# A change to a kernel

A Trainium2 kernel in raw Bass. Each change is traced through the code before it is run; then its result is given, and at the end why.

## The inputs

From the reference program:

~~~python
D_MODEL = 1024
BATCH = 1
SEQ = 1024
DEPTH = 1
D_MIX = D_MODEL
ROPE_THETA = 500000.0
Q_BLOCK = 128
NSA_HEADS = 8
NSA_KV_GROUPS = 2
NSA_HPG = NSA_HEADS // NSA_KV_GROUPS
NSA_HEAD_DIM = 64
NSA_ROPE_DIM = NSA_HEAD_DIM // 4
CMP_BLOCK = 32
CMP_STRIDE = 16
CMP_HIDDEN = 4 * NSA_HEAD_DIM
SLC_BLOCK = 64
SLC_TOPK = 16
WINDOW = 512
FORCE_SCORE = 1e9
MLA_HEADS = 8
MLA_NOPE_DIM = 64
MLA_ROPE_DIM = 32
MLA_V_DIM = 64
MLA_Q_RANK = 384
MLA_KV_RANK = 256
D_FF = 2816
ALPHA = (2.0 * DEPTH) ** 0.25
BETA = (8.0 * DEPTH) ** -0.25
N_MOD = 9
EPS = 1e-5
NSA_Q = NSA_HEADS * NSA_HEAD_DIM
NSA_KV = NSA_KV_GROUPS * NSA_HEAD_DIM
NSA_GATE = 3 * NSA_HEADS
IN_SIZES = [NSA_Q] + [NSA_KV] * 6 + [NSA_GATE, MLA_Q_RANK, MLA_KV_RANK, MLA_ROPE_DIM]
D_IN = sum(IN_SIZES)
kernel_name = "hymba_nsa_mla_macaron_deepnorm_adaln"
_drawn_inputs = setup_inputs
def setup_inputs(seed: int = 0) -> dict:
    key = jax.random.key(seed)
    ks = jax.random.split(key, 24)
    n = lambda k, shape, s: jax.random.normal(k, shape, jnp.float32) * s
    L = DEPTH
    return {
        "x": n(ks[0], (BATCH, SEQ, D_MODEL), 1.0),
        "c": n(ks[1], (BATCH, D_MODEL), 1.0),
        "w_ada": n(ks[2], (L, D_MODEL, N_MOD * D_MODEL), 0.25 * D_MODEL ** -0.5),
        "b_ada": n(ks[3], (L, N_MOD * D_MODEL), 0.01),
        "ln_g": 1.0 + n(ks[4], (L, 3, D_MODEL), 0.02),
        "ln_b": n(ks[5], (L, 3, D_MODEL), 0.02),
        "ffn1_wg": n(ks[6], (L, D_MODEL, D_FF), D_MODEL ** -0.5),
        "ffn1_wu": n(ks[7], (L, D_MODEL, D_FF), D_MODEL ** -0.5),
        "ffn1_wd": n(ks[8], (L, D_FF, D_MODEL), BETA * D_FF ** -0.5),
        "w_in": n(ks[9], (L, D_MODEL, D_IN), D_MODEL ** -0.5),
        "cmp_k_pos": n(ks[10], (L, CMP_BLOCK, NSA_HEAD_DIM), 0.02),
        "cmp_k_w1": n(ks[11], (L, CMP_BLOCK * NSA_HEAD_DIM, CMP_HIDDEN), (CMP_BLOCK * NSA_HEAD_DIM) ** -0.5),
        "cmp_k_w2": n(ks[12], (L, CMP_HIDDEN, NSA_HEAD_DIM), CMP_HIDDEN ** -0.5),
        "cmp_v_pos": n(ks[13], (L, CMP_BLOCK, NSA_HEAD_DIM), 0.02),
        "cmp_v_w1": n(ks[14], (L, CMP_BLOCK * NSA_HEAD_DIM, CMP_HIDDEN), (CMP_BLOCK * NSA_HEAD_DIM) ** -0.5),
        "cmp_v_w2": n(ks[15], (L, CMP_HIDDEN, NSA_HEAD_DIM), CMP_HIDDEN ** -0.5),
        "mla_q_norm": 1.0 + n(ks[16], (L, MLA_Q_RANK), 0.02),
        "mla_kv_norm": 1.0 + n(ks[17], (L, MLA_KV_RANK), 0.02),
        "mla_w_uq": n(ks[18], (L, MLA_Q_RANK, MLA_HEADS * (MLA_NOPE_DIM + MLA_ROPE_DIM)), MLA_Q_RANK ** -0.5),
        "mla_w_ukv": n(ks[19], (L, MLA_KV_RANK, MLA_HEADS * (MLA_NOPE_DIM + MLA_V_DIM)), MLA_KV_RANK ** -0.5),
        "w_out": n(ks[20], (L, D_MIX, D_MODEL), BETA * D_MIX ** -0.5),
        "ffn2_wg": n(ks[21], (L, D_MODEL, D_FF), D_MODEL ** -0.5),
        "ffn2_wu": n(ks[22], (L, D_MODEL, D_FF), D_MODEL ** -0.5),
        "ffn2_wd": n(ks[23], (L, D_FF, D_MODEL), BETA * D_FF ** -0.5),
    }
def setup_inputs(seed=0):
    import zlib
    import numpy as np
    out = dict(_drawn_inputs(seed))
    spreads = {}
    factors = {'b_ada': 7.767,
     'cmp_k_pos': 50.813,
     'cmp_k_w1': 3.713,
     'cmp_k_w2': 3.694,
     'cmp_v_pos': 64.0,
     'mla_q_norm': 8.0,
     'mla_kv_norm': 8.0}
    for name, (base, spread) in spreads.items():
        noise = np.random.default_rng([zlib.crc32(name.encode()), seed]).standard_normal(out[name].shape)
        drawn = base * np.exp(spread * noise) if base else spread * noise
        out[name] = __import__('jax').numpy.asarray(drawn.astype(out[name].dtype))
    for name, factor in factors.items():
        out[name] = (out[name] * factor).astype(out[name].dtype)
    return out
~~~

## The kernel

This version passes the check below. Parts that the changes do not touch are left out, as marked.

~~~python
from contextlib import ExitStack
import concourse.bass as bass
from concourse import mybir
F32 = mybir.dt.float32
F32R = mybir.dt.float32r
ALU = mybir.AluOpType
ACT = mybir.ActivationFunctionType
AX = mybir.AxisListType.X
P = 128
HALF = 512
T = 1024
D = 1024
# ... lines 13 to 15 left out
FC = D_FF // P
# ... lines 17 to 24 left out
HPG = HEADS // GROUPS
# ... lines 26 to 131 left out
class Residual:
# ... lines 133 to 142 left out
    def grow(self, dve, x_sb, i):
        x = x_sb[:, i, :]
        if self.norm_rows is None:
            dve.tensor_scalar(x, x, ALPHA, None, ALU.mult).then_inc(self.ticks, 1)
# ... lines 147 to 149 left out
        dve.scalar_tensor_tensor(out=x, in0=x, scalar=ALPHA, in1=self.gain[:, :], op0=ALU.mult, op1=ALU.mult).then_inc(self.ticks, 1)
        dve.wait_ge(self.ticks, 2 * i + 1)
        dve.scalar_tensor_tensor(out=x, in0=self.offset[:, :], scalar=ALPHA, in1=x, op0=ALU.mult, op1=ALU.add).then_inc(self.ticks, 1)
    def ends(self, i):
        return i + 1 if self.norm_rows is None else 2 * i + 2
class Normalise:
    def __init__(self, s, x_sb, name=""):
        self.x_sb = x_sb
        self.stats = s.sb(name + "stats", [P, TT, 2, 6])
        self.mv = s.sb(name + "mv", [P, TT, 2])
        self.std = s.sb(name + "std", [P, TT])
        self.rstd = s.sb(name + "rstd", [P, TT])
        self.minus_mean = s.sb(name + "minus_mean", [P, TT])
        self.eps = s.sb(name + "eps", [P, 1])
        self.eps_set, self.halved, self.known = s.sem(name + "eps_set"), s.sem(name + "halved"), s.sem(name + "known")
        self.rooted, self.inverted, self.factored = (s.sem(name + x) for x in ("rooted", "inverted", "factored"))
        self.normed = s.sem(name + "normed")
    def set_eps(self, dve):
        dve.memset(self.eps[:, :], EPS).then_inc(self.eps_set, 1)
    def begin(self, dve):
        self.set_eps(dve)
        self.statistics(dve, 0)
    def statistics(self, dve, i):
        for h in range(2):
            dve.bn_stats(self.stats[:, i, h, :], self.x_sb[:, i, h * HALF:(h + 1) * HALF]).then_inc(self.halved, 1)
        dve.wait_ge(self.halved, 2 * (i + 1))
        dve.bn_aggr(self.mv[:, i, :], self.stats[:, i, :, :].rearrange("p h s -> p (h s)")).then_inc(self.known, 1)
    def factor(self, dve, i):
        if i + 1 < TT:
            self.statistics(dve, i + 1)
        self.invert(dve, i)
    def invert(self, dve, i):
        dve.wait_ge(self.rooted, i + 1)
        dve.reciprocal(self.rstd[:, i:i + 1], self.std[:, i:i + 1]).then_inc(self.inverted, 1)
        dve.wait_ge(self.inverted, i + 1)
        dve.scalar_tensor_tensor(out=self.minus_mean[:, i:i + 1], in0=self.mv[:, i, 0:1], scalar=-1.0,
                                 in1=self.rstd[:, i:i + 1], op0=ALU.mult, op1=ALU.mult).then_inc(self.factored, 1)
    def root(self, act, i):
        if i == 0:
            act.wait_ge(self.eps_set, 1)
        act.wait_ge(self.known, i + 1)
        act.activation(self.std[:, i:i + 1], self.mv[:, i, 1:2], ACT.Sqrt, bias=self.eps[:, 0:1]).then_inc(self.rooted, 1)
    def apply(self, act, i):
        if i + 1 < TT:
            self.root(act, i + 1)
        self.normalise(act, i)
    def normalise(self, act, i):
        act.wait_ge(self.factored, i + 1)
        x = self.x_sb[:, i, :]
        act.activation(x, x, ACT.Identity, scale=self.rstd[:, i:i + 1], bias=self.minus_mean[:, i:i + 1]).then_inc(self.normed, 1)
KC = DC // 2
BLEND = ("a11", "s2", "s3", "s1", "a12", "a22", "s4")
WEIGHTS = ("b11", "t2", "t3", "t1", "b21", "t4", "b22")
PRODUCTS = tuple(zip(BLEND, WEIGHTS, (0, 1, 2, 3, 0, 2, 3), (False,) * 4 + (True,) * 3))
PAIRS = FC // 2
P1, P7, P5, P6, P4, P2, P3 = range(7)
QUAD = (0, 1, 1, 0, 0, 1, 1)
JOINS = (False, False, False, True, True, False, False)
LAG = 3
STEP = [(P1, j) for j in range(LAG)]
for j in range(PAIRS):
    STEP += [(P7, j)] + [(P1, j + LAG)] * (j + LAG < PAIRS)
STEP += [(p, j) for p in (P5, P6, P4, P2, P3) for j in range(PAIRS)]
AT = {step: n for n, step in enumerate(STEP)}
STEPS = len(STEP)
RING, SLOTS, LANES = 5, 7, 4
LAST_STEPS = range(STEPS - RING, STEPS)
SPLITS = tuple(2 if p in (P4, P3) else 1 for p, _ in STEP)
COPY_AT, PACE = 4, 7
BACK_FROM, GROW_FROM, ROWS_AT = AT[P5, 4], AT[P5, 8], AT[P4, 0]
COPIES = ((AT[P7, PAIRS - 1] + COPY_AT, P7), (AT[P5, 6], P1), (AT[P5, PAIRS - 1] + COPY_AT, P5))
LAST_AT = (AT[P2, 7], AT[P2, 10], AT[P3, 2], AT[P3, 5])
def cut_no(n):
    return sum(SPLITS[:n + 1])
def parts_of(n):
    return (slice(0, HALF), slice(HALF, D)) if SPLITS[n] == 2 else (slice(0, D),)
def slot_no(n):
    return n
def step_of(q):
    return STEP[q]
def landed(q):
    return sum(32 if step_of(at)[0] in (P1, P4, P2) else 16 for at in range(q % SLOTS, q + 1, SLOTS))
def blends_done(p, j):
# ... lines 233 to 242 stand in the diff
OPEN_HALVES = ((0, 0), (1, 0), (0, 1), (1, 1))
TURN_AFTER = (4, 4, 5, 5, 5, 6, 6, 6)
PLACE = {"g0": 0, "u0": 1, "g1": 2, "u1": 3}
def plain_list(text):
    return tuple((int(x[0]), x[1:3], int(x[3])) for x in text.split())
class ByRows:
    opening = plain_list("0g00 0u00 1g00 1u00 0g01 0u01 1g01 0g10 0u10 1g10 1u10 1u01 0g11 0u11 1g11 1u11")
    quarters = (0, 1, 2, 3)
    slots = ("t1", "b11", "b21", "t4", "t2", "t3", "b22")
    blends = ("a22", "s2", "s1", "s3", "s4", "a11", "a12")
    free = {2: 4 * KC, 3: 4 * KC, 6: 4 * KC, 7: 4 * KC}
    ring = (2, 3, 6, 7)
    def bank(self, m):
        return self.ring[m % 4]
    def placed_by(self, m):
        return max(0, m - 3)
class ByRowsSeam(ByRows):
    def bank(self, m):
        return self.ring[m % 2] if m < 2 * KC else self.ring[m % 4]
    def placed_by(self, m):
        return max(0, m - 1) if m < 2 * KC + 2 else max(2 * KC, m - 3)
class ByColumns:
    opening = plain_list("0g00 0u00 0g10 0u10 1g10 1u10 1g00 1u00 0g01 0u01 1g01 1u01 0g11 0u11 1g11 1u11")
    quarters = (0, 2, 1, 3)
    slots = WEIGHTS
    blends = ("a22", "s2", "s1", "s3", "a11", "s4", "a12")
    early_ring, late_ring = (4, 5, 3, 6), (4, 5)
    free = {3: 2 * KC, 6: 2 * KC, 4: 4 * KC, 5: 4 * KC}
    def bank(self, m):
        return self.early_ring[m % 4] if m < 2 * KC else self.late_ring[m % 2]
    def placed_by(self, m):
        return max(0, m - 3) if m < 2 * KC else max(2 * KC, m - 1)
def mixed_no(f, n):
    return 5 * (f - 2) + n + 1
def mixed_all(f):
    return 5 * (f - 1)
def split_all(f):
    return len(PLAIN) + len(WEIGHTS) * (f - 1)
def made_all(f):
    return 4 * len(PLAIN) + len(PRODUCTS) * (f - 1)
def half_made(f, half):
    if f < 2:
        return OPEN_HALVES.index((f, half)) + 1
    return 2 * f + (1 if half else 2)
class SplitFfn:
    def __init__(self, nc, s, stage, wg, wu, wd, h_dram, ident, plan):
        self.nc, self.h_dram, self.ident, self.plan = nc, h_dram, ident, plan
        self.src = {"g": wg[0].rearrange("(c p) n -> p c n", p=P), "u": wu[0].rearrange("(c p) n -> p c n", p=P)}
        self.src_d = wd[0].rearrange("(f p) n -> f p n", p=P)
        self.banks = s.ps("banks", [P, 8, HALF])
        self.raw = {k: s.sb(f"raw_{k}", [P, DC, P]) for k in "gu"}
        with Scope(nc, stage + "A0") as a:
            self.under_temps = a.sb("under_t", [P, 4, HALF], F32R)
        with Scope(nc, stage + "A") as a:
            self.temps = a.sb("t", [P, 4, HALF])
            self.b_hi, self.b_lo = {}, {}
            for w in self.plan.slots:
                self.b_hi[w] = a.sb(f"{w}_hi", [P, HALF], F32R)
                self.b_lo[w] = a.sb(f"{w}_lo", [P, HALF], F32R)
            self.u2, self.c12, self.c21, self.silu_1 = (a.sb(n, [P, HALF]) for n in ("u2", "c12", "c21", "silu_1"))
            self.u3 = a.sb("u3", [P, 2, HALF])
        with Scope(nc, stage + "B") as b:
            self.d_hi, self.d_lo = [], []
            for m in range(3):
                self.d_hi.append(b.sb(f"d_hi{m}", [P, D], F32R))
                self.d_lo.append(b.sb(f"d_lo{m}", [P, D], F32R))
            self.gain_rows = b.sb("gain_rows", [P, D])
            self.offset_rows = b.sb("offset_rows", [P, D])
            self.p1 = b.sb("p1", [P, 4, HALF])
            self.p5 = b.sb("p5", [P, 4, HALF])
        with Scope(nc, stage + "R", side="right") as r:
            r.sb("x_home", [P, TT, D])
            for m in range(3, RING):
                self.d_hi.append(r.sb(f"d_hi{m}", [P, D], F32R))
                self.d_lo.append(r.sb(f"d_lo{m}", [P, D], F32R))
            self.pair = r.sb("pair", [P, PAIRS, D])
            self.u2_y = r.sb("u2_y", [P, 4, HALF])
            self.spare = r.sb("spare", [P, D])
            self.p7 = r.sb("p7", [P, 4, HALF])
# ... lines 322 to 342 left out
        self.taken, self.gated, self.drained = s.sem("taken"), s.sem("gated"), s.sem("drained")
        self.x_back = [s.sem(f"x_back{i}") for i in range(TT)]
        self.rows_in, self.grown = s.sem("rows_in"), s.sem("grown")
    def product_no(self, f, weight):
        return made_all(f - 1) + [p[1] for p in PRODUCTS].index(weight) + 1
    def plain_no(self, f, what, d):
        return self.plan.opening.index((f, what, d)) + 1
# ... lines 350 to 404 left out
    def split_plain(self, eng, f, w):
        eng.wait_ge(self.rounded, 4 * f + PLAIN.index(w) + 1)
# ... lines 407 to 409 left out
    def split_weight(self, dve, f, w):
        dve.wait_ge(self.rounded, 4 + split_all(f - 1) + WEIGHTS.index(w) + 1)
# ... lines 412 to 433 left out
    def quarter_placed(self, blk, k):
        return KC * self.plan.quarters.index(blk) + k + 1
# ... lines 436 to 455 left out
    def make_s1(self, dve, uf, k):
# ... lines 457 to 459 left out
        dve.tensor_tensor(uf[:, 2, k, :], uf[:, 2, k, :], uf[:, 3, k, :], ALU.add).then_inc(self.s_made["s1"], 1)
# ... lines 461 to 472 left out
    def product(self, pe, f, w):
        a, _, bank, joins = next(p for p in PRODUCTS if p[1] == w)
        pe.wait_ge(self.split, split_all(f - 1) + WEIGHTS.index(w) + 1)
# ... lines 476 to 498 left out
    def plain_product(self, pe, f, what, d):
        t = int(what[1])
        w = {"g": ("b11", "b21"), "u": ("b12", "b22")}[what[0]][d]
        bank, a, slot = 4 * f + PLACE[what], f"a{t + 1}{d + 1}", SLOT[f, w]
        pe.wait_ge(self.split if f else self.first_split, PLAIN.index(w) + 1)
# ... lines 504 to 516 left out
    def keep_p1(self, act, f):
# ... lines 518 to 520 left out
        act.activation(self.u2[:, :], self.banks[:, 4 * (f % 2), :], ACT.Copy).then_inc(self.copied, 1)
    def mix(self, dve, f, n):
        bank = self.banks[:, 4 * (f % 2) + (1, 2, 3, 2, 3)[n], :]
        u2, u3 = self.u2[:, :], self.u3[:, f % 2, :]
        out, base = ((u2, u2), (u3, u2), (u3, u3), (self.c21[:, :], u2), (self.c12[:, :], u2))[n]
# ... lines 526 to 538 left out
        if n == 4:
            dve.scalar_tensor_tensor(out=out, in0=base, scalar=-1.0, in1=bank, op0=ALU.mult, op1=ALU.subtract).then_inc(self.mixed, 1)
        else:
            dve.tensor_tensor(out, base, bank, ALU.add).then_inc(self.mixed, 1)
# ... lines 543 to 557 left out
    def plain_hidden(self, dve, f, t):
# ... lines 559 to 564 left out
        out, gate = ((self.c12[:, :], self.silu_1[:, :]), (self.u3[:, f, :], self.c21[:, :]))[t]
        bank = self.banks[:, 4 * f + PLACE[f"u{t}"], :]
        if t == 0:
            dve.scalar_tensor_tensor(out=out, in0=bank, scalar=-1.0, in1=gate, op0=ALU.mult, op1=ALU.mult).then_inc(self.h_made, 1)
        else:
            dve.tensor_tensor(out, bank, gate, ALU.mult).then_inc(self.h_made, 1)
    def hidden(self, pool, f, n):
        if n == 0:
            pool.wait_ge(self.silu_done, 2 * f + 2)
            u3 = self.u3[:, f % 2, :]
            pool.tensor_tensor(u3, u3, self.c21[:, :], ALU.mult).then_inc(self.h_made, 1)
        else:
            pool.wait_ge(self.mixed, mixed_no(f, 4))
            pool.wait_ge(self.silu_done, 2 * f + 1)
            pool.tensor_tensor(self.c12[:, :], self.c12[:, :], self.silu_1[:, :], ALU.mult).then_inc(self.h_made, 1)
# ... lines 580 to 589 left out
    def slot_vacant(self, sp, q):
# ... lines 591 to 593 left out
        if p in (P5, P6, P4):
            sp.wait_ge(self.t_done, blends_done(p, j))
        if p not in (P5, P6):
            sp.wait_ge(self.d_split, cut_no(AT[p, j]))
    def fill(self, sp, n):
# ... lines 599 to 605 left out
        if p in (P1, P5, P4, P2):
            f, row = {P1: (0, 0), P5: (1, 1), P4: (1, 1), P2: (1, 0)}[p]
# ... lines 608 to 611 left out
        f, e = {P1: (0, 0), P7: (1, 1), P6: (1, 1), P4: (1, 0), P2: (1, 0), P3: (1, 1)}[p]
        sp.dma_start(w, self.weight_at(2 * j + f, e)).then_inc(done, 16)
    def fill_ahead(self, sp, n):
        if n >= LAG and (n - LAG) % 2 == 0 and (n - LAG) // 2 < PAIRS:
# ... lines 616 to 624 left out
    def sum_no(self, p, j):
        return {P6: 0, P3: PAIRS}[p] + j
    def add_hidden(self, pool, p, j):
# ... lines 628 to 631 left out
        if p == P6:
            pool.wait_ge(self.d_split, cut_no(AT[P5, j]))
        else:
            pool.wait_ge(self.d_split, cut_no(AT[P6, j]))
        f, row = {P6: (0, 0), P3: (1, 0)}[p]
        pool.wait_ge(self.h_out, 32 * (2 * j + f + 1))
        pool.dma_start(self.pair[:, j, 0:HALF], self.hidden_at(2 * j + f, row), accum_op=ALU.add).then_inc(done, 16)
# ... lines 639 to 641 left out
    def blend(self, dve, n):
        p, j = STEP[n]
        if p not in (P7, P5, P6, P4):
# ... lines 645 to 647 left out
        if p == P7:
            first = self.slot(AT[P1, j])
            dve.wait_ge(self.pair_in[j % LANES], 32 * (j // LANES + 1))
            dve.tensor_tensor(w, w, t, ALU.subtract).then_inc(self.t_done, 1)
            self.slot_landed(dve, AT[P1, j])
            dve.tensor_tensor(self.slot(n)[:, 0:HALF], first[:, 0:HALF], self.pair[:, j, 0:HALF], ALU.add).then_inc(self.t_done, 1)
            dve.wait_ge(self.t_done, 3 * j + 1)
            dve.tensor_tensor(t, t, first[:, HALF:D], ALU.subtract).then_inc(self.t_done, 1)
        elif p == P5:
            s = self.pair[:, j, 0:HALF]
            dve.wait_ge(self.t_done, 3 * j + 3)
            dve.tensor_tensor(s, s, self.slot(n)[:, 0:HALF], ALU.add).then_inc(self.t_done, 1)
        elif p == P6:
            dve.wait_ge(self.d_split, cut_no(AT[P5, j]))
            dve.tensor_tensor(t, t, w, ALU.subtract).then_inc(self.t_done, 1)
        else:
            dve.wait_ge(self.d_split, cut_no(AT[P6, j]))
            dve.scalar_tensor_tensor(out=t, in0=t, scalar=-1.0, in1=w, op0=ALU.mult, op1=ALU.subtract).then_inc(self.t_done, 1)
    def operand(self, n, part):
        p, j = STEP[n]
        if p in (P5, P6) or (p == P4 and part.start) or (p == P3 and not part.start):
            return self.pair[:, j, part]
        return self.slot(n)[:, part]
    def operand_ready(self, act, n):
        p, j = STEP[n]
        if p in (P1, P4, P2, P3):
            self.slot_landed(act, n)
        if p in (P6, P3):
            self.hidden_added(act, p, j)
        if p in (P7, P5, P6, P4):
# ... lines 678 to 690 left out
    def split_step(self, dve, n):
        m, parts = n % RING, parts_of(n)
        for at, part in enumerate(parts):
            dve.wait_ge(self.d_rounded, cut_no(n) - len(parts) + at + 1)
            dve.tensor_tensor(self.d_lo[m][:, part], self.operand(n, part), self.d_hi[m][:, part].bitcast(F32),
                              ALU.subtract).then_inc(self.d_split, 1)
    def bank_ready(self, pe, p, i):
        if p == P1 and i == 0:
            pe.wait_ge(self.mixed, mixed_all(FC - 2))
            pe.wait_ge(self.silu_done, 2 * (FC - 1))
            pe.wait_ge(self.gate_in, self.gate_count)
        if p == P7 and i == 0:
            pe.wait_ge(self.mixed, mixed_all(FC - 1))
            pe.wait_ge(self.silu_done, 2 * FC - 1)
        if p in (P5, P6, P2):
            pe.wait_ge(self.kept, {P5: 0, P6: 4, P2: 8}[p] + i + 1)
        if p in (P4, P3):
            pe.wait_ge(self.taken, TAKEN[{P4: P6, P3: P2}[p]] + i + 1)
    def multiply(self, pe, n, i):
        p, j = STEP[n]
        hi, lo = self.d_hi[n % RING], self.d_lo[n % RING]
        rows = slice(i * P, (i + 1) * P)
        for at, (h, w) in enumerate(((hi, hi), (hi, lo), (lo, hi))):
            last = pe.matmul(self.banks[:, 4 * QUAD[p] + i, :], h[:, rows], w[:, HALF:D], start=(j == 0 and at == 0 and not JOINS[p]),
                             stop=(j == PAIRS - 1 and at == 2), skip_group_check=True)
        return last
    def step(self, pe, n):
        p, j = STEP[n]
        pe.wait_ge(self.d_split, cut_no(n))
        for i in range(4):
            if j == 0:
                self.bank_ready(pe, p, i)
            last = self.multiply(pe, n, i)
            if j == PAIRS - 1:
                last.then_inc(self.y_done, 1)
        if j < PAIRS - 1:
            last.then_inc(self.stepped, 1)
    def last_steps(self, pe):
        for i in range(4):
            for n in LAST_STEPS:
                if i == 0:
                    pe.wait_ge(self.d_split, cut_no(n))
                last = self.multiply(pe, n, i)
            last.then_inc(self.y_done, 1)
    def step_over(self, eng, n):
        p, j = STEP[n]
        if j == PAIRS - 1:
            eng.wait_ge(self.y_done, 4 * (p + 1))
        else:
            eng.wait_ge(self.stepped, sum(at < PAIRS - 1 for _, at in STEP[:n + 1]))
    def keep(self, act, n):
        for at, p in COPIES:
            if n != at:
                continue
            if p == P1:
                act.wait_ge(self.h_out, 32 * FC)
            for i in range(4):
                act.wait_ge(self.y_done, 4 * p + i + 1)
                act.activation((self.p1, self.p7, self.p5)[p][:, i, :], self.banks[:, 4 * QUAD[p] + i, :], ACT.Copy).then_inc(self.kept, 1)
    def take(self, dve, p, i):
        p1, p5, p7, u2 = (at[:, i, :] for at in (self.p1, self.p5, self.p7, self.u2_y))
        if p == C22:
            dve.wait_ge(self.taken, TAKEN[P6] + i + 1)
            dve.wait_ge(self.kept, i + 1)
            dve.tensor_tensor(p5, u2, p7, ALU.add).then_inc(self.taken, 1)
            return
        bank = self.banks[:, 4 * QUAD[p] + i, :]
        dve.wait_ge(self.y_done, 4 * p + i + 1)
        if p == P6:
            dve.wait_ge(self.kept, 8 + i + 1)
            dve.tensor_tensor(u2, bank, p5, ALU.subtract).then_inc(self.taken, 1)
        elif p == P4:
            dve.wait_ge(self.taken, TAKEN[C22] + i + 1)
            dve.tensor_tensor(p7, bank, p7, ALU.add).then_inc(self.taken, 1)
        elif p == P2:
# ... lines 766 to 778 stand in the diff
                dve.wait_ge(self.grown, self.grown_by)
# ... lines 780 to 788 stand in the diff
            self.split_step(dve, n)
        if n == LAG - 1:
            self.blend(dve, LAG)
        if n + 2 > LAG and n + 2 < STEPS:
            self.blend(dve, n + 2)
        for p in (P6, P4, P2):
            first = AT[p, PAIRS - 1] + COPY_AT
            if n == first:
                for i in range(4):
                    self.take(dve, p, i)
            if p != P6 and first < n <= first + 4:
                self.settle(dve, p, n - first - 1)
            if p == P6 and n in range(first + 1, first + 9, 2):
# ... lines 802 to 807 stand in the diff
        norm_rows, c_col = begin.sb("norm_rows", [8 * DC, P]), begin.sb("c_col", [P, DC])
    final = Normalise(s, x_sb, "last_")
    s.sb("last_base", [P, 48])
    ffn = SplitFfn(nc, s, "ffn1", *weights, h_dram, ident, ByColumns())
    ffn.x_sb, ffn.gate, ffn.h_raw, ffn.gate_count, ffn.grown_by = x_sb, gate, h_raw, 1, TT
    ffn.slots = [ffn.raw[k][:, :, :].rearrange("p c n -> p (c n)") for k in "gu"] + [h_raw[:, :, :].rearrange("p a n -> p (a n)")]
    ffn.slots += [ffn.spare[:, :], ffn.gain_rows[:, :], ffn.offset_rows[:, :], part_late[:, 0, :]]
    b_cols = cols[:, 6 * DC:8 * DC]
    ps = ffn.banks[:, 0, :]
    sums = [ffn.banks[:, at, 0:EARLY * KC] for at in (0, ByColumns.late_ring[0])]
    c_in, rows_in, x_in, table_in = s.sem("c_in"), s.sem("norm_in"), [s.sem(f"x_in{m}") for m in range(4)], s.sem("table_in")
    w_in = [[s.sem(f"w_in{h}_{k}") for k in range(DC)] for h in range(2)]
    filled, silu_ready, rows_turned, cols_out = s.sem("filled"), s.sem("silu_ready"), s.sem("rows_turned"), s.sem("cols_out")
    early, summed, modulated = s.sem("early"), s.sem("summed"), s.sem("modulated")
    zeroed, weighed, gate_summed = s.sem("zeroed"), s.sem("weighed"), s.sem("gate_summed")
    bias_in = [s.sem(f"bias_in{v}") for v in range(LATE)]
    ada_in = [s.sem(f"ada_in{m}") for m in range(2)]
    count = LATE * DC
    columns = ffn.banks[:, 0, 0:2 * DC].rearrange("p (v c) -> p v c", v=2)
    cols_summed, columns_out = s.sem("cols_summed"), s.sem("columns_out")
    w_src = w_ada[0].rearrange("(p k) n -> p k n", k=DC)
    w_early = w_src[:, :, 0:EARLY * D].rearrange("p k (v n) -> p k v n", v=EARLY)
    x_src = x[0].rearrange("(i p) d -> p i d", p=P)
    b_src = b_ada.rearrange("l (v n) -> l v n", n=D)
    block = s.block()
    @block.sync
    def _(sp):
        sp.dma_start(c_col[:, :], c.rearrange("b (p k) -> (b p) k", k=DC)).then_inc(c_in, 16)
        for at, rows in ((0, ln_g[0].rearrange("n (c p) -> (n c) p", p=P)), (3 * DC, ln_b[0].rearrange("n (c p) -> (n c) p", p=P)),
                         (6 * DC, b_ada[:, 0:EARLY * D].rearrange("l (n p) -> (l n) p", p=P))):
            sp.dma_start(norm_rows[at:at + rows.shape[0], :], rows).then_inc(rows_in, 16)
        for h in range(2):
            for k in range(DC):
                sp.dma_start(early_w[:, h, k, :, :], w_early[:, k, :, h * HALF:(h + 1) * HALF]).then_inc(w_in[h][k], 16)
                if h == 1 and k == 4:
                    ffn.load_next(sp, 0)
            for t in range(2):
                tiles, cols_of = slice(4 * t, 4 * t + 4), slice(h * HALF, (h + 1) * HALF)
                sp.dma_start(x_early[:, tiles, cols_of], x_src[:, tiles, cols_of]).then_inc(x_in[2 * h + t], 16)
                if h == 0 and t == 0:
                    ffn.load(sp, 0)
        sp.dma_start(table[:, :, :], rope_table.rearrange("(i p) d -> p i d", p=P)).then_inc(table_in, 16)
        sp.wait_ge(table_in, 16)
        for f in range(1, FC):
            if f + 1 < FC:
                ffn.load_next(sp, f)
            ffn.store_hidden(sp, f - 1)
            if f <= LATE:
                sp.wait_ge(zeroed, f)
                sp.dma_start(part_late[0:1, f - 1, :], b_src[:, EARLY + f - 1, :]).then_inc(bias_in[f - 1], 16)
        sp.wait_ge(weighed, count)
        for n in range(LAG):
            ffn.fill(sp, n)
        sp.wait_ge(ffn.made, made_all(FC - 1))
        for n in range(LAG, STEPS):
            ffn.fill_ahead(sp, n)
            if n == LAG + 4:
                ffn.store_hidden(sp, FC - 1)
            if BACK_FROM <= n < BACK_FROM + TT:
                i = n - BACK_FROM
                sp.wait_ge(ffn.d_split, cut_no(n - PACE))
                sp.dma_start(x_sb[:, i, :], x_src[:, i, :]).then_inc(ffn.x_back[i], 16)
    @block.gpsimd
    def _(pool):
        def bring(n):
            if n < count:
                v, k = divmod(n, DC)
                if n >= 2:
                    pool.wait_ge(weighed, n - 1)
                pool.dma_start(ada[:, n % 2, :], w_src[:, k, (EARLY + v) * D:(EARLY + v + 1) * D]).then_inc(ada_in[n % 2], 16)
        pool.memset(ones[:, :], 1.0)
        pool.memset(ident[:, :], 0.0).then_inc(filled, 1)
        pool.wait_ge(filled, 1)
        pool.affine_select(out=ident[:, :], in_=ident[:, :], compare_op=ALU.not_equal, fill=1.0, base=0, pattern=[[-1, P]],
                           channel_multiplier=1).then_inc(filled, 1)
        ffn.mix_weights(pool, 2)
# ... lines 884 to 899 left out
        for p in (P6, P3):
            for j in range(PAIRS):
                ffn.add_hidden(pool, p, j)
    @block.scalar
    def _(act):
# ... lines 905 to 943 left out
        for f in range(2, FC):
# ... lines 945 to 949 left out
            else:
                act.wait_ge(gate_summed, 1)
                act.activation(gate[:, :], ffn.banks[:, 1:3, :].rearrange("p a n -> p (a n)"), ACT.Copy, scale=0.5,
# ... lines 953 to 959 left out
        for n in range(1, STEPS):
# ... lines 961 to 966 left out
            if n - 1 in LAST_AT:
                final.root(act, LAST_AT.index(n - 1))
            if n - 3 in LAST_AT:
                final.normalise(act, LAST_AT.index(n - 3))
# ... lines 971 to 978 left out
    def _(dve):
        def weigh_early(h, k):
            dve.wait_ge(w_in[h][k], 16)
            part = early_part[:, h, :, :]
            if k == 0:
                dve.tensor_scalar(part, early_w[:, h, k, :, :], silu_c[:, k:k + 1], None, ALU.mult).then_inc(early, 1)
            else:
                dve.wait_ge(early, DC * h + k)
                dve.scalar_tensor_tensor(out=part, in0=early_w[:, h, k, :, :], scalar=silu_c[:, k:k + 1], in1=part, op0=ALU.mult,
                                         op1=ALU.add).then_inc(early, 1)
        def modulate(h):
            dve.wait_ge(summed, h + 1)
            for v, place in enumerate((shift, scale)):
                at = slice(v * DC + h * KC, v * DC + (h + 1) * KC)
                dve.tensor_tensor(place[:, h * KC:(h + 1) * KC], sums[h][:, v * KC:(v + 1) * KC], b_cols[:, at],
                                  ALU.add).then_inc(modulated, 1)
        def weigh(n):
            if n < count:
# ... lines 997 to 1002 left out
                dve.scalar_tensor_tensor(out=part_late[:, v, :], in0=ada[:, n % 2, :], scalar=silu_c[:, k:k + 1],
                                         in1=part_late[:, v, :], op0=ALU.mult, op1=ALU.add).then_inc(weighed, 1)
        dve.wait_ge(silu_ready, 1)
        dve.wait_ge(cols_out, 1)
        dve.tensor_scalar(b_cols[:, DC:2 * DC], b_cols[:, DC:2 * DC], 1.0, None, ALU.add).then_inc(cols_out, 1)
# ... lines 1008 to 1082 left out
        for n in range(1, STEPS):
            ffn.down(dve, n)
            if n in LAST_AT:
                i = LAST_AT.index(n)
                dve.wait_ge(ffn.drained, WEIGHED[P4] + i + 1)
                final.statistics(dve, i)
            if n - 2 in LAST_AT:
                final.invert(dve, LAST_AT.index(n - 2))
        for i in range(TT // 2, TT):
            dve.wait_ge(ffn.drained, WEIGHED[P2] + i - TT // 2 + 1)
            half_statistics(i, 0)
        for i in range(TT // 2, TT):
            ffn.take(dve, P3, i - TT // 2)
            ffn.settle(dve, P3, i - TT // 2)
            dve.wait_ge(ffn.drained, WEIGHED[P3] + i - TT // 2 + 1)
# ... lines 1098 to 1102 left out
    def _(pe):
# ... lines 1104 to 1145 left out
        pe.wait_ge(ffn.taken, TAKEN[P4] + 4)
        column_sums(pe, ones, part_late, (1, 2), columns, cols_summed)
def feed_forward_last(nc, weights, h_dram, x_rows, gate_dram, norm_rows, ident, x_early, x_sb, uf, gate, h_raw, rest, n, norm_cols, shift,
# ... lines 1149 to 1155 left out
    ffn.x_sb, ffn.gate, ffn.h_raw, ffn.gate_count, ffn.grown_by = x_sb, gate, h_raw, 16, 0
# ... lines 1157 to 1170 left out
    def _(sp):
# ... lines 1172 to 1179 left out
        for f in range(1, FC):
            if f + 1 < FC:
                ffn.load_next(sp, f)
            if f == 2:
                ffn.blended(sp)
                sp.dma_start(gate[:, :], gate_dram.to_broadcast([P, D])).then_inc(ffn.gate_in, 16)
# ... lines 1186 to 1189 left out
            if f in FETCH_AT:
                i = FETCH_AT.index(f)
# ... lines 1192 to 1194 left out
            if f - 2 in FETCH_AT:
                i = FETCH_AT.index(f - 2)
# ... lines 1197 to 1203 left out
        for n in range(LAG, STEPS):
# ... lines 1205 to 1211 left out
            if n - AT[P2, 0] in range(0, 2 * SHARED, 2):
                i = (n - AT[P2, 0]) // 2
# ... lines 1214 to 1227 left out
    def _(pool):
# ... lines 1229 to 1232 left out
        for f in range(2, FC):
# ... lines 1234 to 1238 left out
            if f - 1 in FETCH_AT:
                i = FETCH_AT.index(f - 1)
# ... lines 1241 to 1243 left out
                pool.tensor_tensor(passing(i), passing(i), g_row[:, :], ALU.mult).then_inc(gain_applied, 1)
                pool.wait_ge(gain_applied, i + 1)
                pool.tensor_tensor(passing(i), passing(i), b_row[:, :], ALU.add).then_inc(offset_added, 1)
        ffn.hidden(pool, FC - 1, 1)
        for j in range(PAIRS):
            ffn.add_hidden(pool, P6, j)
        for j in range(PAIRS):
            ffn.add_hidden(pool, P3, j)
        pool.wait_ge(out_in, 32)
        pool.wait_ge(based, 16 * SHARED)
        for i in range(TT // 2):
            pool.wait_ge(scaled, i + 1)
            pool.dma_start(out_dram[0, i * P:(i + 1) * P, :], x_sb[:, i, :], accum_op=ALU.add).then_inc(stored_first, 16)
        for i in range(TT // 2, SHARED):
            pool.wait_ge(final.normed, i + 1)
            pool.dma_start(out_dram[0, i * P:(i + 1) * P, :], x_sb[:, i, :], accum_op=ALU.add).then_inc(stored_first, 16)
    @block.scalar
    def _(act):
# ... lines 1262 to 1328 left out
        for n in range(1, STEPS):
            ffn.round_step(act, n)
            ffn.keep(act, n)
            if n - 1 in LAST_AT:
                final.root(act, LAST_AT.index(n - 1))
            if n - 3 in LAST_AT:
                final.normalise(act, LAST_AT.index(n - 3))
# ... lines 1336 to 1342 left out
    def _(dve):
        def scale_tile(i):
            dve.wait_ge(final.normed, i + 1)
            dve.tensor_tensor(x_sb[:, i, :], x_sb[:, i, :], g_row[:, :], ALU.mult).then_inc(scaled, 1)
# ... lines 1347 to 1354 left out
        dve.tensor_tensor(gain[:, :], norm_cols[:, 0, n, :], scale, ALU.mult).then_inc(folded, 1)
        dve.tensor_tensor(offset[:, :], norm_cols[:, 1, n, :], scale, ALU.mult).then_inc(offset_scaled, 1)
        dve.wait_ge(offset_scaled, 1)
        dve.tensor_tensor(offset[:, :], offset[:, :], shift, ALU.add).then_inc(folded, 1)
        for i in range(TT // 2):
            mix.take(dve, 1, i)
            dve.wait_ge(mix.taken, TT + i + 1)
# ... lines 1362 to 1370 left out
        for i in range(TT // 2, TT):
            mix.take(dve, 1, i)
            dve.wait_ge(mix.taken, TT + i + 1)
# ... lines 1374 to 1427 left out
        for m in range(1, STEPS):
            ffn.down(dve, m)
            if m in LAST_AT:
                i = LAST_AT.index(m)
                dve.wait_ge(ffn.drained, WEIGHED[P4] + i + 1)
                final.statistics(dve, i)
            if m - 2 in LAST_AT:
                final.invert(dve, LAST_AT.index(m - 2))
            if m - 5 in LAST_AT:
                if m - 5 == LAST_AT[0]:
                    dve.wait_ge(out_in, 32)
                scale_tile(LAST_AT.index(m - 5))
        for i in range(TT // 2, TT):
            dve.wait_ge(ffn.drained, WEIGHED[P2] + i - TT // 2 + 1)
            half_statistics(i, 0)
        for i in range(TT // 2, TT):
            x = x_sb[:, i, :]
            ffn.take(dve, P3, i - TT // 2)
            ffn.settle(dve, P3, i - TT // 2)
            dve.wait_ge(ffn.drained, WEIGHED[P3] + i - TT // 2 + 1)
# ... lines 1448 to 1451 left out
            dve.scalar_tensor_tensor(out=x, in0=x, scalar=final.mv[:, i, 0:1], in1=g_row[:, :], op0=ALU.subtract,
                                     op1=ALU.mult).then_inc(centred, 1)
# ... lines 1454 to 1459 left out
            for half in ([slice(0, D)] if i < TT - 1 else [slice(0, HALF), slice(HALF, D)]):
                dve.scalar_tensor_tensor(out=x[:, half], in0=x[:, half], scalar=final.rstd[:, i:i + 1], in1=b_row[:, half],
                                         op0=ALU.mult, op1=ALU.add).then_inc(finished, 1)
    @block.tensor
    def _(pe):
# ... lines 1465 to 1472 left out
        pe.wait_ge(mix.taken, 2 * TT)
# ... lines 1474 to 1487 left out
class Chunks:
    SLOTS = 4
    def __init__(self, s, w_dram, width, gate_dram=None, begun=False, places=None):
# ... lines 1491 to 1494 left out
        if gate_dram is not None:
            self.gate = places[1] if places else s.sb("gate", [P, w_dram.shape[1]])
# ... lines 1497 to 1509 left out
    def ahead(self, sp):
        if self.gate_dram is not None:
            sp.dma_start(self.gate[:, :], self.gate_dram.to_broadcast(list(self.gate.shape))).then_inc(self.gate_in, 16)
        for c in range(self.SLOTS):
            self.load(sp, 0, c)
def project_in(nc, stage, chunks, blocks, x_sb, n_norm, norm_cols, shift, scale, ident, ones, part_late, gate_dram, shifts, scales,
# ... lines 1516 to 1518 left out
    with Scope(nc, stage) as s:
# ... lines 1520 to 1524 left out
        gate = s.sb("gate", [P, 2, DC])
# ... lines 1526 to 1528 left out
            cols = t.ps("cols", [P, 4, DC])
# ... lines 1530 to 1532 left out
        used, row_done, taken = s.sem("used"), s.sem("row_done"), s.sem("taken")
# ... lines 1534 to 1552 left out
        def _(sp):
# ... lines 1554 to 1566 left out
            with nc.allow_non_contiguous_dma(reason="two gates, one column each chunk"):
                for v in range(2):
                    sp.dma_start(gate_dram[v].rearrange("(c p) -> p c", p=P), gate[:, v, :]).then_inc(gate_out, 16)
# ... lines 1570 to 1581 left out
        def _(act):
# ... lines 1583 to 1588 left out
            def take(n, tiles):
                for i in tiles:
                    act.wait_ge(row_done, n * TT + i + 1)
                    act.activation(out[:, i, bass.ds(n * width, width)], acc[:, i, 0:width], ACT.Copy).then_inc(taken, 1)
            act.wait_ge(folded, 2)
            for kind, m in opening:
# ... lines 1595 to 1598 left out
                if kind == "weight" and m == slots:
                    act.wait_ge(cols_summed, 1)
                    for v, part in enumerate((1.0, 0.5)):
                        act.activation(gate[:, v, :], cols[:, v, :], ACT.Copy, scale=part, bias=part).then_inc(gate_made, 1)
# ... lines 1603 to 1621 left out
        def _(dve):
# ... lines 1623 to 1625 left out
            dve.tensor_tensor(gain[:, :], norm_cols[:, 0, n_norm, :], scale, ALU.mult).then_inc(folded, 1)
            dve.tensor_tensor(offset[:, :], norm_cols[:, 1, n_norm, :], scale, ALU.mult).then_inc(offset_scaled, 1)
            dve.wait_ge(offset_scaled, 1)
            dve.tensor_tensor(offset[:, :], offset[:, :], shift, ALU.add).then_inc(folded, 1)
# ... lines 1630 to 1643 left out
            def one(n):
                for c in range(slots, DC):
                    make_lo(n, c)
                    if isinstance(n, int):
                        if c == slots:
                            dve.wait_ge(taken, n * TT)
# ... lines 1650 to 1656 left out
        def _(pe):
            def rows(n, c, tiles):
                for i in tiles:
                    if c == 0 and (not isinstance(n, int) or n > 0):
                        pe.wait_ge(taken, (n - 1) * TT + i + 1)
# ... lines 1662 to 1699 left out
class ProjectOut:
    def __init__(self, nc, stage, chunks, hi_late, u_raw, u_hi, u_lo, out, reload):
        self.chunks, self.hi_late, self.lo_late = chunks, hi_late, None
        self.u_raw, self.u_hi, self.u_lo, self.out, self.reload = u_raw, u_hi, u_lo, out, reload
        with Scope(nc, stage) as s:
            self.acc = s.ps("acc", [P, TT, HALF])
            self.gated, self.hi_ready, self.split = s.sem("gated"), s.sem("hi_ready"), s.sem("split")
            self.used, self.row_done, self.taken = s.sem("used"), s.sem("row_done"), s.sem("taken")
# ... lines 1708 to 1721 left out
    def act(self, act):
        slots = Chunks.SLOTS
        for q in range(2 * DC):
# ... lines 1725 to 1727 left out
            act.wait_ge(self.gated, q + 1)
# ... lines 1729 to 1735 left out
    def low(self, dve, q):
        raw = self.chunks.raw[:, q % Chunks.SLOTS, :]
        cols = slice(q // DC * HALF, (q // DC + 1) * HALF)
        self.landed(dve, q)
        dve.tensor_tensor(raw, raw, self.chunks.gate[:, cols], ALU.mult).then_inc(self.gated, 1)
# ... lines 1741 to 1748 left out
    def take(self, dve, n, i):
        dve.wait_ge(self.row_done, n * TT + i + 1)
        at = self.out[:, i, n * HALF:(n + 1) * HALF]
        dve.tensor_tensor(at, at, self.acc[:, i, :], ALU.add).then_inc(self.taken, 1)
# ... lines 1753 to 1760 left out
    def rows(self, pe, n, c, tiles):
        q = n * DC + c
        for i in tiles:
            if n and c == 0:
                pe.wait_ge(self.taken, i + 1)
# ... lines 1766 to 1785 left out
def rope_rows(eng, at, heads, half, cos, sin, tmp, ticks):
# ... lines 1787 to 1792 left out
    eng.tensor_tensor(a, x1, wide(cos), ALU.mult).then_inc(sem, 1)
    eng.tensor_tensor(b, x2, wide(sin), ALU.mult).then_inc(sem, 1)
    eng.tensor_tensor(c, x2, wide(cos), ALU.mult).then_inc(sem, 1)
    eng.tensor_tensor(d, x1, wide(sin), ALU.mult).then_inc(sem, 1)
    eng.wait_ge(sem, n + 4)
    eng.tensor_tensor(x1, a, b, ALU.subtract).then_inc(sem, 1)
    eng.tensor_tensor(x2, c, d, ALU.add).then_inc(sem, 1)
# ... lines 1800 to 1821 left out
def sparse_inputs(nc, stage, h, table, gates, ident, pos, w1_sb, w_in, w2, k_hi, k_lo, v, kc_hi, kc_lo, vc, rstd):
    with Scope(nc, stage) as s:
# ... lines 1824 to 1944 left out
        def _(dve):
            dve.memset(eps[:, :], EPS).then_inc(eps_set, 1)
            for kv in range(2):
# ... lines 1948 to 1954 left out
                for a in range(CMP_PAIRS):
                    seen = x2[:, kv, :, a:a + 8 * (N_CMP - 1) + 1:8]
                    dve.tensor_scalar(blocks[:, kv, a, :, 0:N_CMP], seen, pos_sb[:, kv, a:a + 1], None,
                                      ALU.add).then_inc(placed, 1)
# ... lines 1959 to 1979 left out
            dve.tensor_scalar(gates[:, :, :], gates[:, :, :], 1.0, None, ALU.add)
# ... lines 1981 to 2128 left out
class Unit:
    def __init__(self, blocks, keys, first_row, key_of, widths, mask_of, value_of, group, opens, closes, gate, before, terms,
# ... lines 2131 to 2139 left out
        self.gate = gate
        self.before = before
# ... lines 2142 to 2177 left out
    cols = (4 - u.first_row(u.blocks[k])) * P
# ... lines 2179 to 2198 left out
def pool_price(u, step):
    kind, n, k = step
    own = 145 + (4 - u.first_row(u.blocks[k])) * u.keys * 1.67
    return own + (1100 if u.gate is not None and n < 2 * TT and k == len(u.blocks) - 1 else 0)
PRICES = {"pe": pe_price, "act": act_price, "dve": dve_price, "pool": pool_price}
LATENCY = 180
def plan(units, copies, first, slack):
# ... lines 2206 to 2222 left out
    before = lambda n: max((m for m in range(n) if units[m].room is units[n].room), default=None)
# ... lines 2224 to 2231 left out
    def needs(engine, x):
# ... lines 2233 to 2251 left out
        if kind == "score":
            found += [("dve", z) for z in scoring[:scoring.index(x)] if z[0] == "stage" and z[1] <= n]
# ... lines 2254 to 2291 left out
class Attend:
# ... lines 2293 to 2424 left out
    def dve(self, dve):
        guards = 0
        for step in self.order["dve"]:
# ... lines 2428 to 2459 left out
            elif kind == "factor":
                b = n % SUMS
                dve.wait_ge(self.exped, self.last_score[n] + 1)
                if u.gate is None:
                    dve.tensor_scalar(self.floor[:, b, :], self.sums[:, b, :], 1e-30, None, ALU.max).then_inc(self.floored, 1)
                else:
                    dve.scalar_tensor_tensor(out=self.floor[:, b, :], in0=self.sums[:, b, :], scalar=1e-30, in1=u.gate,
                                             op0=ALU.max, op1=ALU.mult).then_inc(self.floored, 1)
# ... lines 2468 to 2472 left out
    def pool(self, pool):
        for step in self.order["pool"]:
# ... lines 2475 to 2480 left out
            pool.tensor_tensor(at, at, by, ALU.mult).then_inc(self.weighed, 1)
            if self.beside is not None and k == len(u.blocks) - 1:
                self.beside(pool, n)
def sparse_attention(nc, stage, h, k_hi, k_lo, v, kc_hi, kc_lo, vc, gates, ident, ident_r, causal, window, compressed,
                     rstd, ahead):
    with Scope(nc, stage) as s:
        q = s.sb("q", [P, 2, HPG, P], F32R)
        class Staging:
# ... lines 2489 to 2503 left out
            def dve(self, dve, t, side):
                for rows, hi, lo in self.places(t, side):
                    last = dve.scalar_tensor_tensor(out=lo, in0=rows, scalar=NSA_SCALE, in1=hi.bitcast(F32),
                                                    op0=ALU.mult, op1=ALU.subtract)
                return last
        def unit(g, i, branch):
            gate = gates[:, i, g * HPG * 3 + (1, 2, 0)[branch]:(g + 1) * HPG * 3:3]
# ... lines 2511 to 2526 left out
            return Unit(blocks, keys, lambda j: 0, key_of, [len(blocks) * keys] * 4, lambda r: mask, value,
                        g * TT + tiles.index(i), branch == 0, branch == 2, gate, [g * TT + i] if branch == 0 else [], 2, 220,
                        rooms[branch, i, g])
        def scale_latents(pool, n):
            if n < 2 * TT:
# ... lines 2532 to 2534 left out
                pool.tensor_scalar(at, at, rstd[:, which, i:i + 1], None, ALU.mult)
        class Folding:
# ... lines 2537 to 2545 left out
            def dve(self, dve, group, out_ps, other):
                g, i = group // TT, tiles[group % TT]
                for own, here, there in self.halves(group, out_ps):
                    at = h[own, i, COL_Q + g * HPG * HD:COL_Q + (g + 1) * HPG * HD].rearrange("p (c q) -> p c q", c=2)
                    last = dve.tensor_tensor(at, here, other[own, 0:2 * P].rearrange("p (c q) -> p c q", c=2), ALU.add)
# ... lines 2551 to 2565 left out
def latent_attention(nc, stage, h, k_hi, k_lo, kv_hi, kv_lo, ukv_hi, ukv_lo, v, ident, ident_r, causal, inputs, behind):
    with Scope(nc, stage) as s:
# ... lines 2568 to 2620 left out
        class Folding:
# ... lines 2622 to 2625 left out
            def dve(self, dve, group, out_ps, other):
# ... lines 2627 to 2629 left out
                return dve.tensor_tensor(at, out_ps[own, :].rearrange("p (r q) -> p r q", q=P),
                                         other[own, :].rearrange("p (r q) -> p r q", q=P), ALU.add)
# ... lines 2632 to 2662 left out
def layer(nc, x, c, w_ada, b_ada, ln_g, ln_b, ffn1_wg, ffn1_wu, ffn1_wd, w_in, cmp_k_pos, cmp_k_w1, cmp_k_w2,
# ... lines 2664 to 2671 left out
    with Scope(nc, "all") as a, Scope(nc, "far", side="right") as far:
# ... lines 2673 to 2679 left out
        cols = far.sb("cols", [P, 8 * DC])
        norm_cols = cols[:, 0:6 * DC].rearrange("p (a n c) -> p a n c", a=2, n=3)
        x_out = a.sem("x_out")
        with ExitStack() as h_alive:
            with Scope(nc, "cmp_w", side="right") as early:
                cmp_w1 = early.sb("w1", [P, 2, CMP_PAIRS, CMP_HIDDEN])
            with Scope(nc, "mix_in", side="right") as r:
                with Scope(nc, "late") as t:
# ... lines 2688 to 2695 left out
                    with Scope(nc, "ffn1") as w:
                        gate, h_raw = w.sb("gate", [P, D]), w.sb("h_raw", [P, 2, HALF])
                        feed_forward_first(nc, c, w_ada, b_ada, ln_g, ln_b, x, rope_table, (ffn1_wg, ffn1_wu, ffn1_wd), h_dram[0],
                                           ident, ones, table, shift[:, 0, :], scale[:, 0, :], silu_c, cols, part_late, x_early,
                                           x_early, early_w, early_part, uf, ada, gate, h_raw, w, shift, scale)
# ... lines 2701 to 2742 left out
            with Scope(nc, "out_w") as early:
                early.sb("base", [P, 4 * T])
                out_raw, out_gate = early.sb("raw", [P, Chunks.SLOTS, HALF]), early.sb("gate", [P, D])
# ... lines 2746 to 2776 left out
        with Scope(nc, "ffn2") as w:
            with Scope(nc, "plain2") as p:
                uf = p.sb("u", [P, 4, KC, HALF])
            gate, h_raw = w.sb("gate", [P, D]), w.sb("h_raw", [P, 2, HALF])
            out_rows = (w.sb("g_row", [P, D]), w.sb("b_row", [P, D])), norm_rows(2)
            rest = w.sb("rest", [P, 4 * KC * HALF - 4 * D])
            feed_forward_last(nc, (ffn2_wg, ffn2_wu, ffn2_wd), h_dram[1], x_rows, gate_dram[1:2, :], norm_rows(1), ident, x_sb, x_sb,
                              uf, gate, h_raw, rest, 1, norm_cols, shift[:, 2, :], scale[:, 2, :], w, out_rows, out, mix)
# ... lines 2785 to 2808 left out
~~~

## The check

Each version is built for the chip and then run in the instruction-level simulator with its race detector on. The run must end, and the outputs must be finite and agree with the reference within bounds. A version can fail by a data race, a semaphore race, a deadlock, NaN or inf, wrong values, a read of memory that it has not written, or a refusal by the build. The simulator fills memory that was never written with NaN and refuses most reads of bytes that still belong to an earlier tile.

## Change 1, to the kernel above

~~~diff
--- before.py
+++ after.py
@@ -233,10 +233,11 @@
     return {P7: 3 * j + 2, P5: 3 * PAIRS + j + 1, P6: 4 * PAIRS + j + 1, P4: 5 * PAIRS + j + 1}[p]
 SHARED = TT - 1
 FETCH_AT = tuple(range(5, 5 + 2 * TT, 2))
-C22 = 7
+C22, U2 = 7, 8
 TAKEN = {P6: 0, C22: 4, P4: 8, P2: 12, P3: 16}
-WEIGHED = {C22: 0, P4: 4, P2: 8, P3: 12}
-TILES = {C22: (0, 1), P4: (0, 0), P2: (1, 0), P3: (1, 1)}
+WEIGHED = {C22: 0, U2: 4, P4: 8, P2: 12, P3: 16}
+EARLY_U2 = (AT[P4, PAIRS - 1], AT[P2, 0], AT[P2, 1], AT[P2, 2])
+TILES = {C22: (0, 1), U2: (1, 1), P4: (0, 0), P2: (1, 0), P3: (1, 1)}
 PLAIN = ("b11", "b12", "b21", "b22")
 SLOT = {(0, "b11"): "t1", (0, "b12"): "b11", (0, "b21"): "b21", (0, "b22"): "t4",
         (1, "b11"): "t2", (1, "b12"): "t3", (1, "b21"): "b22", (1, "b22"): "t1"}
@@ -766,13 +767,13 @@
             dve.wait_ge(self.kept, 4 + i + 1)
             dve.tensor_tensor(p1, bank, p1, ALU.add).then_inc(self.taken, 1)
         else:
-            dve.wait_ge(self.taken, TAKEN[C22] + i + 1)
-            dve.tensor_tensor(u2, bank, u2, ALU.add).then_inc(self.taken, 1)
+            dve.wait_ge(self.drained, WEIGHED[U2] + i + 1)
+            dve.tensor_tensor(u2, bank, self.gate[:, HALF:D], ALU.mult).then_inc(self.taken, 1)
     def settle(self, dve, p, i):
         t, e = TILES[p]
         cols = slice(e * HALF, (e + 1) * HALF)
         x = self.x_sb[:, 4 * t + i, cols]
-        y = {C22: self.p5, P4: self.p7, P2: self.p1, P3: self.u2_y}[p][:, i, :]
+        y = {C22: self.p5, U2: self.u2_y, P4: self.p7, P2: self.p1, P3: self.u2_y}[p][:, i, :]
         if p == C22 and i == 0:
             dve.wait_ge(self.gate_in, self.gate_count)
             if self.grown_by:
@@ -780,9 +781,10 @@
             else:
                 for at in range(TT):
                     dve.wait_ge(self.x_back[at], 16)
-        dve.wait_ge(self.taken, TAKEN[p] + i + 1)
-        dve.tensor_tensor(y, y, self.gate[:, cols], ALU.mult).then_inc(self.gated, 1)
-        dve.wait_ge(self.gated, WEIGHED[p] + i + 1)
+        dve.wait_ge(self.taken, TAKEN[C22 if p == U2 else p] + i + 1)
+        if p != P3:
+            dve.tensor_tensor(y, y, self.gate[:, cols], ALU.mult).then_inc(self.gated, 1)
+            dve.wait_ge(self.gated, WEIGHED[p] + i + 1)
         dve.tensor_tensor(x, x, y, ALU.add).then_inc(self.drained, 1)
     def down(self, dve, n):
         if n:
@@ -802,6 +804,8 @@
                 i = (n - first) // 2
                 self.take(dve, C22, i)
                 self.settle(dve, C22, i)
+        if n in EARLY_U2:
+            self.settle(dve, U2, EARLY_U2.index(n))
 def feed_forward_first(nc, c, w_ada, b_ada, ln_g, ln_b, x, rope_table, weights, h_dram, ident, ones, table, shift, scale, silu_c,
                        cols, part_late, x_sb, x_early, early_w, early_part, uf, ada, gate, h_raw, s, shifts, scales):
     with Scope(nc, "ffn1_begin") as begin:
~~~

### Trace

1. The hunks, in order.
   - Constants: `U2 = 8` is new. `WEIGHED` becomes C22 0, U2 4, P4 8, P2 12, P3 16. `TILES[U2]` is (1, 1), the same tile as P3. `EARLY_U2` names four steps.
   - `take`, P3 branch: the wait moves from `taken` to `drained`, and the result becomes bank times `gate[:, HALF:D]`, written over `u2_y`.
   - `settle`: the `y` map gains U2 → `u2_y`.
   - `settle`: the `taken` wait uses C22's base for U2, and the gate multiply with its `gated` wait is skipped for P3.
   - `down`: `settle(dve, U2, ...)` runs at the steps in `EARLY_U2`.

2. Step numbers. FC is 22, so PAIRS is 11. The opening mix of P1 and P7 has 22 steps, with `AT[P7, 10]` = 21. P5 is 22–32, P6 33–43, P4 44–54, P2 55–65 and P3 66–76, so STEPS is 77. `EARLY_U2` is (54, 55, 56, 57). `LAST_AT` is (62, 65, 68, 71).

3. DVE order in `down`. For P6, first = 43 + 4 = 47, where the four P6 takes run. C22 runs at n in range(48, 56, 2), that is 48, 50, 52, 54 with i = 0 to 3. P4 takes at 58 and settles at 59–62. P2 takes at 69 and settles at 70–73. At n = 54 the loop runs C22's take and settle for i = 3 first, and the new `if n in EARLY_U2` after the loop then runs U2 for i = 0. U2 for i = 3 is at 57, before P4's first settle at 59.

4. Does `drained` still count correctly? C22 gives 1–4, U2 5–8, P4 9–12, P2 13–16 and P3 17–20. All come from `settle` on DVE, in this order, and match the new bases 0, 4, 8, 12, 16. No group interleaves with another, because C22's last settle precedes U2's first within n = 54.

5. Does `gated` match? C22 raises it to 4, U2 to 8, P4 to 12 and P2 to 16. Each `wait_ge(self.gated, WEIGHED[p] + i + 1)` asks for its own multiply: U2 with i = 0 asks for 5, P4 with i = 0 asks for 9, and P2 with i = 3 asks for 16. P3 neither increments nor waits. The total stays 16, as before, when P3 was the fourth group.

6. Does `taken` match? P6 gives 1–4, C22 5–8, P4 9–12, P2 13–16 and P3 17–20; `TAKEN` is untouched. U2 has no take, and the expression `C22 if p == U2 else p` avoids a missing key. For i = 3 it waits for 8, reached at n = 54; U2's settle of i = 3 is at 57.

7. Could U2's in-place multiply of `u2_y` overtake a reader or the writer? P6's take writes `u2`; C22's take waits `TAKEN[P6] + i + 1` and then reads `u2` into `p5`. U2 waits for C22's own increment, which completes after that read, so both the RAW from P6 and the WAR against C22 are closed by `taken >= 4 + i + 1`. P4 writes `p7` and P2 writes `p1`, and neither reads `u2`. The only other reader of the old value was P3's take, and that operand is gone.

8. Within U2's settle the product goes into `u2_y`, then the `gated` wait, then `x += y`. This matters because the Trainium skill's VectorE page says that DRAIN does not make a same-engine read-after-write safe; the semaphore wait stands there.

9. Now P3's take. It overwrites `u2_y[:, i, :]`, which U2's second instruction reads. `wait_ge(self.drained, WEIGHED[U2] + i + 1)` is 5 to 8, exactly that instruction's completion. The removed wait on `taken` guarded the C22 read of `u2`; U2's settle already waited on that count before `drained` could reach 5 + i, so the order is kept transitively.

10. P3's settle skips the multiply. Is the fresh `u2_y` ordered before the add? `wait_ge(self.taken, TAKEN[P3] + i + 1)` is 17 to 20, raised by the take itself, so the add sees the product. The earlier write of the same `x` slice by U2 is covered by the `drained` wait in the take.

11. Legality. `bank` is `[P, 512]` fp32 in PSUM, `gate[:, HALF:D]` is `[P, 512]` in SBUF, and the output is in SBUF. Only one tensor input is in PSUM, which the PSUM page allows for VectorE. The bank's writes are guarded as before by `y_done >= 4 * 6 + i + 1`, a line left in place.

12. Is the arithmetic the same? Before: x + (P3 + u2)·gate. After: x + u2·gate + P3·gate. `TILES[U2]` and `TILES[P3]` both give t = 1, e = 1, and cols is HALF:D, the slice in the take. `JOINS[P3]` is False and the P3 matmul starts its group at j = 0, so the bank holds P3 alone and u2 is not counted twice. Only rounding changes.

13. Is `x` ready for rows 4–7 at n = 54? Previously the first touch of those rows here was P2 at 70. C22 with i = 0, at n = 48, waits `grown >= grown_by`, with `grown_by` = TT = 8 in the first network, and otherwise `x_back[at] >= 16` for all eight tiles. It also waits `gate_in`. Both waits stand earlier on DVE, so all eight tiles and the gate are in. The lines that raise `grown` are left out.

14. Are there readers of rows 4–7 between 54 and 70? `LAST_AT` statistics and `normalise` touch tiles 0–3. Statistics at n = 62 ask for `drained` 9; P4's settles supply 9–12 by 62, and tile 0's C22 half is counted in the first 4. The tail's `half_statistics(i, 0)` waits 13–16 for P2. The full wait per tile is 17–20 for P3, and U2 is done by then. The last network's DMAs at `AT[P2, 0]` onward are left out, so their operands are not guessed.

15. Deadlock: U2 waits only on increments made earlier by DVE. P3's take waits `drained` 5–8, reached by n = 57, long before the tail. PE waits for `TAKEN[P2] + i + 1` and `TAKEN[P4] + 4`, which are unchanged.

16. Weighing. Counts, buffer reuse and algebra all close on printed lines. The riskiest access is P3's take overwriting `u2_y` while U2 may still read it, closed by `dve.wait_ge(self.drained, WEIGHED[U2] + i + 1)`. What remains is an unprinted wait on `drained` with a literal count, or an unprinted user of rows 4–7. The forecast is a pass.

Verdict before the run: it passes the check (chance of passing: 90 in 100).

### Result

The version passed the check.

## Why change 1 passed

A near version deadlocked:

~~~text
DeadlockException: Deadlock detected!
simulate(): machine quiescent with 7 timeline(s) still parked — deadlock:
  Core 0: DVE waits for an instruction of its own.
  The program has branches, so an instruction said to be still to come may never run.
  Core 0: DVE is stuck at I-3604 (TensorTensor, kernel.py:788): ffn1_gated (Sem165) is 4 and must be >= 5. DVE I-3609 (TensorTensor, kernel.py:786) would add 1, but comes 3 instructions after this wait, on the same engine; 11 more instructions would add to it.
[cut]
~~~

From that version to this one:

~~~diff
--- before.py
+++ after.py
@@ -794,6 +794,4 @@
         if n + 2 > LAG and n + 2 < STEPS:
             self.blend(dve, n + 2)
-        if n in EARLY_U2:
-            self.settle(dve, U2, EARLY_U2.index(n))
         for p in (P6, P4, P2):
             first = AT[p, PAIRS - 1] + COPY_AT
@@ -807,4 +805,6 @@
                 self.take(dve, C22, i)
                 self.settle(dve, C22, i)
+        if n in EARLY_U2:
+            self.settle(dve, U2, EARLY_U2.index(n))
 def feed_forward_first(nc, c, w_ada, b_ada, ln_g, ln_b, x, rope_table, weights, h_dram, ident, ones, table, shift, scale, silu_c,
                        cols, part_late, x_sb, x_early, early_w, early_part, uf, ada, gate, h_raw, s, shifts, scales):
~~~

The place most easily broken is the shared counter `gated`. `settle` raises it by one for its multiply and then runs `dve.wait_ge(self.gated, WEIGHED[p] + i + 1)`, so the DVE must settle the groups in the order of their `WEIGHED` bases. That rule comes from the code.

`EARLY_U2` starts at 54, the step at which C22 settles its last tile, i = 3. In the near version the U2 call stood before the `for p in (P6, P4, P2)` loop. At n = 54 C22 had raised `gated` to 3. U2's multiply for i = 0 made it 4, and its wait asked for `WEIGHED[U2] + 0 + 1` = 5. The message says exactly this: `ffn1_gated` "is 4 and must be >= 5", and the next increment (I-3609, likely C22's multiply for i = 3) "comes 3 instructions after this wait, on the same engine". The DVE waited on itself.

In this version `if n in EARLY_U2:` follows the loop. C22 brings `gated` to 4, U2 brings it to 5, and the wait is met. The same order keeps `drained` at 4 before U2 supplies 5 to 8, which P3's take waits for.

On a chip. No chip run of this version is shown, and a pass in the simulator leaves that open.

The trace in hindsight. The forecast was right. Steps 3 to 5 decided it: C22's i = 3 settle runs before U2's i = 0 within n = 54, and "U2 with i = 0 asks for 5" is met only in that order. Step 16 put the most risk on the overwrite of `u2_y`; the near version broke at the `gated` order instead, which those steps had already closed.

Steps 13 and 14 left open the lines that raise `grown` and the last network's DMAs, and step 16 left open unprinted waits on `drained`. The pass settles those doubts for this run in the simulator only.

To carry over. When a new group of work joins a counter whose waits use a fixed base per group, check at the first step where two groups meet that the issuing engine finishes the lower group first.
